# A change to a kernel

A Trainium2 kernel in Tile. Each change is traced through the code before it is run; then its result is given, and at the end why.

## The inputs

From the reference program:

~~~python
D_MODEL = 1024
BATCH = 1
SEQ = 256
DEPTH = 2
N_A_LAYERS = DEPTH // 2
N_B_LAYERS = DEPTH - N_A_LAYERS
D_SSM = D_MODEL
SSM_GROUP = 16
N_GROUPS = D_SSM // SSM_GROUP
STATE = 64
N_HEADS = 16
HEAD_DIM = 64
D_ATT = N_HEADS * HEAD_DIM
D_FF = 2816
CONV_W = 3
Q_BLOCK = 128
EPS = 1e-6
DT_MIN = 1e-3
DT_MAX = 1e-1
N_HEADS_A = 16
N_KV_A = 4
HEAD_DIM_A = 64
WINDOW = 128
N_HEADS_B = 8
KEY_DIM_B = 128
VAL_DIM_B = 128
CONV_K = 4
CHUNK = 64
NUM_BUCKETS = 32
MAX_DISTANCE = 128
DN_ALPHA = (2 * DEPTH) ** 0.25
DN_BETA = (8 * DEPTH) ** -0.25
LN_EPS = 1e-5
NORM_EPS = 1e-6
NEG_INF = -1e30
Q_A = N_HEADS_A * HEAD_DIM_A
KV_W = N_KV_A * HEAD_DIM_A
QK_B = N_HEADS_B * KEY_DIM_B
V_B = N_HEADS_B * VAL_DIM_B
CONV_CH = 2 * QK_B + V_B
SPLIT_SIZES = (Q_A, KV_W, KV_W, CONV_CH, N_HEADS_B, N_HEADS_B, V_B, 2 * D_MODEL)
N_IN = sum(SPLIT_SIZES)
SPLIT_POINTS = tuple(int(s) for s in np.cumsum(SPLIT_SIZES)[:-1])
_drawn_inputs = setup_inputs
def setup_inputs(seed=0):
    out = dict(first_inputs(seed))
    for name, value in second_inputs(seed + 1).items():
        if name != "x":
            out[name + "_2"] = value
    return out
def setup_inputs(seed=0):
    import zlib
    import numpy as np
    out = dict(_drawn_inputs(seed))
    spreads = {}
    factors = {'norm_mix': 5.139,
     'norm_ffn': 2.668,
     'norm_kv': 5.112,
     'norm_final': 2.723,
     'ssm_a_re': 8.0,
     'ssm_b_re': 3.231,
     'ssm_b_im': 3.204,
     'ssm_c_re': 3.255,
     'ssm_c_im': 3.207,
     'ffn_conv_b': 7.917,
     'dn_norm_g_2': 6.942,
     'sinks_2': 8.0,
     'rel_bias_2': 3.131}
    for name, (base, spread) in spreads.items():
        noise = np.random.default_rng([zlib.crc32(name.encode()), seed]).standard_normal(out[name].shape)
        drawn = base * np.exp(spread * noise) if base else spread * noise
        out[name] = __import__('jax').numpy.asarray(drawn.astype(out[name].dtype))
    for name, factor in factors.items():
        out[name] = (out[name] * factor).astype(out[name].dtype)
    return out
~~~

## The kernel

This version passes the check below. Parts that the changes do not touch are left out, as marked.

~~~python
from contextlib import ExitStack
import numpy as np
import concourse.bass as bass
import concourse.tile as tile
from concourse import mybir
from concourse._compat import with_exitstack
F32 = mybir.dt.float32
F32R = mybir.dt.float32r
AF = mybir.ActivationFunctionType
ALU = mybir.AluOpType
PSUM = bass.MemoryType.PSUM
P = 128
T = 256
# ... lines 14 to 20 left out
class Tensor:
# ... lines 22 to 27 left out
    def transpose(self, out, in_, ident):
        self.now += 0.11
        self.pe.transpose(out, in_, ident)
# ... lines 31 to 34 left out
        return self.want is None or self.want in self.c.done
# ... lines 36 to 53 left out
        elif fill and (want is None or want in c.done):
# ... lines 55 to 61 left out
class Core:
    def __init__(self, ctx, tc, I, O):
        self.tc, self.nc, self.I, self.O = tc, tc.nc, I, O
# ... lines 65 to 72 left out
        self.ident = self.const.tile([P, P], F32, name="ident")
        nc.sync.dma_start(out=self.ident, in_=I["ident"])
# ... lines 75 to 82 left out
    def pool(self, ctx, name, bufs, **kw):
        return ctx.enter_context(self.tc.tile_pool(name=name, bufs=bufs, **kw))
    def ps(self, *shape):
        b = self.psum.tile([P, 512], F32, name="ps")
        if not shape:
            return b
        n = int(np.prod(shape))
        names = "abc"[:len(shape)]
        return b[:, :n].rearrange(f"p ({' '.join(names)}) -> p {' '.join(names)}", **dict(zip(names, shape)))
    def weight_pools(self, ctx, raw, parts):
        self.raw, self.wp = self.pool(ctx, "raw", raw), self.pool(ctx, "wp", parts)
    def hold_pools(self, ctx, parts, raw=0):
# ... lines 95 to 99 left out
    def split(self, h, l, src, share=0):
        o = [self.nc.scalar.copy(out=h, in_=src).ins]
        n = src.shape[-1] - share
        for e, c in ((self.nc.vector, slice(0, n)), (self.nc.gpsimd, slice(n, None))):
            if c.start != src.shape[-1]:
                r = e.tensor_tensor(out=l[..., c], in0=src[..., c], in1=h.bitcast(F32)[..., c], op=ALU.subtract)
                o.append(r.ins)
# ... lines 107 to 116 left out
    def behind_norm(self):
        order = ExitStack()
        for ins in self.norm:
            order.enter_context(self.tc.issue_after(ins))
# ... lines 121 to 126 left out
    def cols(self, out, w, x):
        for k in range(KD):
            a = slice(k * P, (k + 1) * P)
            self.mm3(out, (w[0][:, a], w[1][:, a]), (x[0][:, k, :], x[1][:, k, :]), k == 0, k == KD - 1)
    def rows(self, acc, w, t, g, start, stop, halves=(0, 1)):
        s = slice(t * P, (t + 1) * P)
        for n in halves:
            a = slice(n * 512, n * 512 + 512)
            self.mm3(acc[2 * t + n], (g[0][:, s], g[1][:, s]), (w[0][:, a], w[1][:, a]), start, stop)
    def cols_steps(self, out, w, x):
        for k in range(KD):
            a = slice(k * P, (k + 1) * P)
# ... lines 139 to 141 left out
    def toks(self, out, ws, x, t):
        s = slice(t * P, (t + 1) * P)
        for k in range(KD):
            a = slice((k % 4) * T, (k % 4) * T + T)
# ... lines 146 to 172 left out
    def act(self, **kw):
        return self.nc.scalar.activation(**kw)
# ... lines 175 to 213 left out
    def rstd(self, ms, eps, scale=1.0):
        nc = self.nc
        v = self.tiny.tile([P, 1], F32, name="v")
        nc.gpsimd.tensor_scalar(out=v, in0=ms, scalar1=scale, scalar2=eps, op0=ALU.mult, op1=ALU.add)
# ... lines 218 to 224 left out
    def flip(self, hT, xn, t, halves=(0, 1)):
        for q in halves:
            ps = self.ps(4, P)
            for j in range(4):
                k = q * 4 + j
                self.pe.transpose(ps[:, j, :], xn[:, k * P:(k + 1) * P], self.ident)
            o = slice(q * 4, q * 4 + 4), slice(t * P, (t + 1) * P)
            self.norm = self.split(hT[0][:, o[0], o[1]], hT[1][:, o[0], o[1]], ps)
    def rms_stat(self, t, update=None):
        nc = self.nc
        ss = self.tiny.tile([P, 3], F32, name="ss")
        for i in range(2):
            s = slice(i * 512, (i + 1) * 512)
# ... lines 238 to 243 left out
    def rms(self, t, r, g, out=None):
        xn = self.nrm.tile([P, D], F32, name="xn") if out is None else out
        for i in range(2):
            s = slice(i * 512, (i + 1) * 512)
            o = self.nc.vector.scalar_tensor_tensor(out=xn[:, s], in0=self.x[:, t, s], scalar=r, in1=g[:, s],
                                                    op0=ALU.mult, op1=ALU.mult)
            self.norm = [o.ins]
        return xn
    def ln(self, t, acc, scale, g, b):
        nc, x = self.nc, self.x
        stt = nc.vector.scalar_tensor_tensor
        st = self.tiny.tile([P, 2, 6], F32, name="st")
        pre = self.nrm.tile([P, D], F32, name="xn")
        halves = [slice(i * 512, (i + 1) * 512) for i in range(2)]
        for i, s in enumerate(halves):
            stt(out=pre[:, s], in0=acc[i], scalar=scale, in1=x[:, t, s], op0=ALU.mult, op1=ALU.add)
# ... lines 260 to 263 left out
        for s in halves:
            stt(out=pre[:, s], in0=pre[:, s], scalar=mv[:, 0:1], in1=g[:, s], op0=ALU.subtract, op1=ALU.mult)
        for s in halves:
            self.norm = [stt(out=x[:, t, s], in0=pre[:, s], scalar=r, in1=b[:, s], op0=ALU.mult, op1=ALU.add).ins]
# ... lines 268 to 279 left out
    def conv_gate(self, cw, cb):
        nc = self.nc
        def gate(pool, ps, m):
            g = ps[:, 0, :]
            a = pool.tile([P, T], F32, name="cv")
            nc.scalar.activation(out=a, in_=g, func=AF.Copy, scale=cw[:, 2, m:m + 1])
# ... lines 286 to 292 left out
    def ffn(self, x, state, up, down, gate, tail, after):
        nc = self.nc
        with ExitStack() as ctx:
# ... lines 296 to 313 left out
            def turn():
                yield "first"
                yield HOP
                for m in range(2):
                    ps = self.ps(2, T)
                    for c in range(2):
                        for t in range(2):
                            self.pe.transpose(ps[:, c, t * P:(t + 1) * P], state[c][:, t, m * P:(m + 1) * P], self.ident)
                    gated(m, ps)
            def main():
                for m in range(2, MF + LAG):
# ... lines 325 to 332 left out
                    if j < 0:
                        continue
# ... lines 335 to 352 left out
NG, GC, NP = 64, 16, 64
# ... lines 354 to 368 left out
def ssm(c, yT, after):
    nc, I = c.nc, c.I
    V, S, G, PE = nc.vector, nc.scalar, nc.gpsimd, c.pe
    def tt(o, a, b, op, e=V):
        e.tensor_tensor(out=o, in0=a, in1=b, op=op)
        return o
    def stt(o, a, s, b, op0, op1):
        V.scalar_tensor_tensor(out=o, in0=a, scalar=s, in1=b, op0=op0, op1=op1)
        return o
    def ts(o, a, s1, s2, op0, op1=None):
        V.tensor_scalar(out=o, in0=a, scalar1=s1, scalar2=s2, op0=op0, **({} if op1 is None else dict(op1=op1)))
# ... lines 380 to 384 left out
    with ExitStack() as ctx:
        one = c.pool(ctx, "s1", 1)
# ... lines 387 to 400 left out
        row = c.pool(ctx, "row", 4)
        turn = one.tile([P, 2], F32, name="turn")
        turn_h, turn_l = (one.tile([P, NG], F32, name=n) for n in ("turnh", "turnl"))
        with ExitStack() as prep:
# ... lines 405 to 414 left out
            S.dma_start(out=ldt, in_=I["ssm_log_dt"])
            ar, ai = load(sm, "ssm_ar", NG, e=S), load(sm, "ssm_ai", NG, e=S)
            for t in range(2):
                for i in range(2):
                    s = slice(i * 512, i * 512 + 512)
# ... lines 420 to 423 left out
            G.memset(base, float(np.exp(1.0)))
            power = G.tensor_tensor(out=ldt, in0=base, in1=ldt, op=ALU.pow)
            dg = sm.tile([NG, NG], F32, name="dg")
            V.tensor_scalar(out=dg, in0=c.ident[:NG, :NG], scalar1=ldt, scalar2=None, op0=ALU.mult)
            on = sm.tile([NG, P], F32, name="on")
# ... lines 429 to 433 left out
            with c.tc.issue_after(power.ins):
                for tile_, lo, hi in ((m0, 1.0, 0.0), (m1, 0.0, 1.0), (sg, 1.0, -1.0)):
                    G.memset(tile_[0:NP], lo)
                    G.memset(tile_[NP:P], hi)
                for v, lo, hi in ((W[:, 0, 0], 1.0, 0.0), (W[:, 1, 0], 0.0, -1.0)):
                    G.memset(v[0:NP], lo)
                    G.memset(v[NP:P], hi)
                G.tensor_scalar(out=turn[:, :1], in0=sg, scalar1=TWO_PI, scalar2=0.0, op0=ALU.mult, op1=ALU.add)
                G.memset(turn[:, 1:], 0.5 * np.pi)
                for v in Sx + D8:
                    G.memset(v[:, :, 0:1], 0.0)
                for m in M:
                    G.memset(m, 0.0)
# ... lines 447 to 452 left out
            S.activation(out=hy, in_=ad, func=AF.Tanh, scale=0.5)
# ... lines 454 to 456 left out
            for part in (PI_A, PI_B, PI_C):
                th = stt(small(), k, -part, th, ALU.mult, ALU.add)
            ts(th, th, 3.1415925, -3.1415925, ALU.min, ALU.max)
            sn, sh = small(), small()
            S.activation(out=sn, in_=th, func=AF.Sin)
            S.activation(out=sh, in_=th, func=AF.Sin, scale=0.5)
            ts(dn, hy, -1.0, 1.0, ALU.mult, ALU.add)
            V.reciprocal(out=dn, in_=dn)
            stt(mag, hy, 1.0, dn, ALU.add, ALU.mult)
            cs = mul(sh, sh)
            ts(cs, cs, -2.0, 1.0, ALU.mult, ALU.add)
            l1 = small(3)
            tt(l1[:, 0], mag, cs, ALU.mult)
            tt(l1[:, 1], mag, sn, ALU.mult)
            ts(l1[:, 2], l1[:, 1], -1.0, None, ALU.mult)
            def square(l):
# ... lines 473 to 475 left out
                stt(o[:, 1], l[:, 0], 2.0, l[:, 1], ALU.mult, ALU.mult)
                stt(o[:, 2], l[:, 0], 2.0, l[:, 2], ALU.mult, ALU.mult)
                return o
            lr, li = l1[:, 0], l1[:, 1]
# ... lines 480 to 482 left out
            lm = ts(small(), lr, -1.0, None, ALU.add)
# ... lines 484 to 489 left out
            stt(Z[:, 0, 7], fr, m0, t0, ALU.mult, ALU.add)
            t1 = ts(small(), fi, m0, None, ALU.mult)
            stt(Z[:, 1, 7], fr, m1, t1, ALU.mult, ALU.subtract)
# ... lines 493 to 495 left out
            def step(R, src, dst, n, l, e=V):
                sh_ = [P, 2, n, NG]
                ta, tb = (v[:, :, :n] for v in (tmp[:2] if R is Z else tmp[2:]))
                tt(ta, R[:, :, src], l[:, None, 0:1].to_broadcast(sh_), ALU.mult, e)
                tt(tb, R[:, ::-1, src], l[:, 1:3, None].to_broadcast(sh_), ALU.mult, e)
                tt(R[:, :, dst], ta, tb, ALU.add, e)
            l2 = square(l1)
            l4 = square(l2)
            for n, l in ((1, l1), (2, l2), (4, l4)):
                step(Z, slice(8 - n, 8), slice(8 - 2 * n, 8 - n), n, l)
            for n, l in ((1, l1), (2, l2), (4, l4)):
                step(W, slice(0, n), slice(n, 2 * n), n, l, G if WP_[0] else V)
            step(W, slice(4, 5), slice(8, 9), 1, l4, G if WP_[0] else V)
# ... lines 509 to 514 left out
            for part in (PI_A, PI_B, PI_C):
                t8 = stt(small(), k8, -part, t8, ALU.mult, ALU.add)
# ... lines 517 to 520 left out
        def turns(q):
            g = slice(q * EG, (q + 1) * EG)
            sh_ = [P, EG, NC]
            a, b, r = (eb.tile([P, EG, NC], F32, name=n) for n in ("ea", "eb", "er"))
            wide = lambda v: v[:, g, None].to_broadcast(sh_)
            cc = count[:, None, :].to_broadcast(sh_)
# ... lines 527 to 534 left out
            S.activation(out=Es[:, g], in_=a, func=AF.Sin, scale=turn[:, :1])
            S.activation(out=a, in_=a, func=AF.Abs)
            S.activation(out=Er[:, g], in_=a, func=AF.Sin, scale=-TWO_PI, bias=turn[:, 1:])
# ... lines 538 to 542 left out
        def inputs(kt):
            w = c.unit(I["ssm_w_in"][kt], SH_I)
            pu = c.ps(T)
            yield from c.cols_steps(pu, w, hx)
            S.copy(out=uT[:, kt, :], in_=pu)
            c.done.add(f"u{kt}")
        def regroup(kt):
            yield f"u{kt}"
            yield HS
            uc = row.tile([NC, 8, TS, GC], F32, name="row")
            ut = uT[:, kt, :].rearrange("p (c t) -> p t c", t=TS)
            for hf in range(2):
                pt = c.ps(4, P)
                for t in range(4):
                    PE.transpose(pt[:NC, t, :], ut[:, hf * 4 + t, :], c.ident)
                S.copy(out=uc[:, :, hf * 4:hf * 4 + 4, :].rearrange("c g t h -> c t g h"),
                       in_=pt[:NC].rearrange("c t (g h) -> c t g h", g=8))
            yield HS
            pq = c.ps(8, NC)
            for g in range(8):
                PE.transpose(pq[:, g, :], uc[:, g].rearrange("c t h -> c (t h)"), c.ident[:NC, :NC])
            S.copy(out=U[:, kt], in_=pq)
            c.done.add(f"U{kt}")
        f2 = lambda v: v.rearrange("p g c -> p (g c)")
        def group(kt):
            if kt < SL:
                yield BEGIN + kt * SPACE - PE.now
            gs = slice(kt * 8, kt * 8 + 8)
            pb = {n: load(par, n, 8, GC, src=I["ssm_" + n][kt]) for n in ("b_re", "b_im", "c_re", "c_im")}
            out = []
            for R, n, x, y, pool, name in ((Z, TS, "b_re", "b_im", q3, "gt"), (W, TS + 1, "c_re", "c_im", cq, "ca")):
# ... lines 574 to 576 left out
                f = lambda i: R[:, i, :, gs].rearrange("p k g -> p g k")[:, :, :, None].to_broadcast(sh_)
                h = lambda v: pb[v][:, :, None, :].to_broadcast(sh_)
                tt(o, f(0), h(x), ALU.mult)
                tt(p, f(1), h(y), ALU.mult, G)
                add = (G if R is W and kt >= GADD else V).tensor_tensor(out=o, in0=o, in1=p, op=ALU.add).ins
                last = last if R is W and kt >= GADD else add
                out.append(o)
            gt, ca = out
            with c.tc.issue_after(last):
                for q in TURNS.get(kt, ()):
                    turns(q)
            if kt == GATE:
# ... lines 589 to 591 left out
            kr = row.tile([GC, 8, P], F32, name="row")
            for hf in range(2):
                hs = slice(hf * 4, hf * 4 + 4)
                pt = c.ps(4, P)
                for g in range(4):
                    PE.transpose(pt[:, g, :], gt[:, hf * 4 + g].rearrange("p t h -> p (t h)"), c.ident)
                S.copy(out=gT[:, hs, :], in_=pt)
            yield 0.1
            for hf in range(2):
                hs = slice(hf * 4, hf * 4 + 4)
                pt = c.ps(4, P)
                for g in range(4):
                    gi = hf * 4 + g
                    PE.matmul(pt[:GC, g, :], lhsT=gt[:, gi, TS - 1, :], rhs=ca[:, gi, :TS, :], start=True, stop=True)
                S.copy(out=kr[:, hs, :], in_=pt[:GC])
            m, sx, d8 = M[kt % SL], Sx[kt % SL], D8[kt % SL]
# ... lines 608 to 610 left out
            yield f"U{kt}"
            yield HS
            pv = c.ps(8, NC)
            for g in range(8):
                PE.matmul(pv[:, g, :], lhsT=gT[:, g, :], rhs=U[:, kt, g, :], start=True, stop=True)
            v = q1.tile([P, 8, NC], F32, name="v")
            S.copy(out=v, in_=pv)
            S.copy(out=d8[:, :, 1:], in_=r8[:, gs, None].to_broadcast([P, 8, NC - 1]))
# ... lines 619 to 637 left out
            ys = row.tile([NC, TS, 8, GC], F32, name="row")
            for hf in range(2):
                hs = slice(hf * 4, hf * 4 + 4)
                py = c.ps(4, P)
                for g in range(4):
                    gi = hf * 4 + g
                    PE.matmul(py[:NC, g, :], lhsT=U[:, kt, gi, :], rhs=m[:, gi, :], start=True, stop=False)
                    PE.matmul(py[:NC, g, :], lhsT=sx[:, gi, :], rhs=ca[:, gi, 1:, :], start=False, stop=True)
                S.copy(out=ys[:, :, hs, :].rearrange("c t g h -> c g t h"),
# ... lines 647 to 649 left out
            for t in range(TS):
                PE.transpose(pz[:, t, :], ys[:, t].rearrange("c g h -> c (g h)"), c.ident[:NC, :NC])
            pre = q1.tile([P, NC, TS], F32, name="pre")
            stt(pre, uT[:, kt, :].rearrange("p (c t) -> p c t", t=TS), dsk[:, kt:kt + 1],
                pz.rearrange("p t c -> p c t"), ALU.mult, ALU.add)
            y = pre.rearrange("p c t -> p (c t)")
            S.activation(out=y, in_=y, func=AF.Gelu_apprx_tanh)
            c.split(yT[0][:, kt, :], yT[1][:, kt, :], y)
            c.done.add(f"y{kt}")
        weave(c, [[group(kt) for kt in range(n, KD, SL)] for n in range(SL)] + [[regroup(kt) for kt in range(KD)]],
              [inputs(kt) for kt in range(KD)] + after)
class Glu:
# ... lines 662 to 669 left out
    def gate(self, t, acc):
        for i in range(2):
            self.c.act(out=self.th[:, t, i * 512:i * 512 + 512], in_=acc[i], func=AF.Tanh, scale=0.5)
        yield 0
    def run(self, tail, after):
        c = self.c
        stt = c.nc.vector.scalar_tensor_tensor
        with ExitStack() as ctx:
            c.hold_pools(ctx, 4, 2)
            self.th = th = c.pool(ctx, "glu", 1).tile([P, 2, D], F32, name="th")
            def prod(t, acc):
                def update(i, s):
                    stt(out=th[:, t, s], in0=th[:, t, s], scalar=1.0, in1=acc[i], op0=ALU.add, op1=ALU.mult)
                    stt(out=c.x[:, t, s], in0=th[:, t, s], scalar=0.5, in1=c.x[:, t, s], op0=ALU.mult, op1=ALU.add)
# ... lines 684 to 690 left out
def stick_breaking(c, hk, state, place_q, g_q, oT, after):
    nc, I = c.nc, c.I
    V, S, PE = nc.vector, nc.scalar, c.pe
    c.done = {"in0", "in1"}
    B = P + 1
    with ExitStack() as ctx:
        one = c.pool(ctx, "a1", 1)
# ... lines 698 to 702 left out
        before = one.tile([P, P], F32, name="before")
# ... lines 704 to 713 left out
        def keys(m):
            w = c.unit(I["kv_w_k"][m], SH_S)
            pk = c.ps(T)
            yield from c.cols_steps(pk, w, xk)
            S.copy(out=kT[:, m, :], in_=pk)
# ... lines 719 to 726 left out
        def query(m):
# ... lines 728 to 731 left out
            S.activation(out=qs[m], in_=pq, func=AF.Copy, scale=0.125)
            c.done.add(f"k{m}")
        def value(n, p):
            S.activation(out=v[:, :, n * T:n * T + T], in_=p, func=AF.Copy, scale=0.5)
# ... lines 736 to 745 left out
        def head(i):
            m, r = i // 2, slice(i % 2 * 64, i % 2 * 64 + 64)
            f = slice(i * 64, i * 64 + 64)
# ... lines 749 to 755 left out
            c.act(out=th[:, :, :P], in_=z, func=AF.Tanh, scale=0.5)
            diag = th[:, 0:3:2, :P]
            V.tensor_tensor(out=diag, in0=diag, in1=before[:, None, :].to_broadcast([P, 2, P]), op=ALU.min)
            a = wk.tile([P, 3 * B], F32, name="a")
            V.tensor_scalar(out=a, in0=flat, scalar1=-0.5, scalar2=0.5, op0=ALU.mult, op1=ALU.add)
            run = wk.tile([P, 3 * B + 1], F32, name="run")
            V.tensor_tensor_scan(out=run[:, 3 * B - 1::-1], data0=a[:, ::-1], data1=begin[:, ::-1], initial=1.0,
                                 op0=ALU.mult, op1=ALU.add)
            w = a[:, :3 * P].rearrange("p (b k) -> p b k", k=P)
            V.scalar_tensor_tensor(out=w, in0=th[:, :, :P], scalar=1.0,
                                   in1=run[:, 1:].rearrange("p (b k) -> p b k", k=B)[:, :, :P],
                                   op0=ALU.add, op1=ALU.mult)
            yield 4 * HOP
            pt = c.ps(3, P)
            for b in range(3):
                PE.transpose(pt[:, b], w[:, b], c.ident)
            wt = run[:, :3 * P].rearrange("p (b k) -> p b k", k=P)
            S.copy(out=wt, in_=pt)
            yield f"v{m // 2}"
            yield HOP
            if m not in po:
                po[m] = c.ps(T)
            PE.matmul(po[m][r, :P], lhsT=v[:, 0, f], rhs=wt[:, 0], start=True, stop=True)
            PE.matmul(po[m][r, P:], lhsT=v[:, 0, f], rhs=wt[:, 1], start=True, stop=False)
            PE.matmul(po[m][r, P:], lhsT=v[:, 1, f], rhs=wt[:, 2], start=False, stop=True)
            left[m] -= 1
            if left[m] == 0:
                c.split(oT[0][:, m, :], oT[1][:, m, :], po[m])
                c.done.add(f"o{m}")
        pair = lambda m: (keys(m), query(m))
        fill = [first(), keys(0), turn(), keys(1), query(0), query(1), *pair(2), *pair(3), *pair(4), *pair(5),
                *pair(6), *pair(7), values(2), values(3)]
        weave(c, [[head(i) for i in range(n, 16, LANES)] for n in range(LANES)], fill + after, drain=True)
CH = 64
NH = 8
NHH = NH // 2
NEG = -1e30
# ... lines 793 to 802 stand in the diff
SH_G = SH_B = SH_Z = 640
SH_S = 0
HOP = 2.4
def hybrid(c, i, hT, state, place):
    nc, I = c.nc, c.I
    V, S, G, PE = nc.vector, nc.scalar, nc.gpsimd, c.pe
    W = lambda n: I["w_in_2_" + n][i]
    tt = lambda o, a, b, op, e=V: e.tensor_tensor(out=o, in0=a, in1=b, op=op)
    stt = lambda o, a, s, b, op0, op1, e=V: e.scalar_tensor_tensor(out=o, in0=a, scalar=s, in1=b, op0=op0, op1=op1)
    c.done = {"in0", "in1"}
    hx = c.ktiles(hT)
    late = []
    hop = lambda n=1: n * (HM2 if late else HM)
    with ExitStack() as ctx:
        one = c.pool(ctx, "m1", 1)
        small = c.pool(ctx, "mu", 4)
        pools = {n: c.pool(ctx, "m" + n, b) for n, b in (("k2", K2), ("k1", K1), ("keep1", KE1), ("keep2", KE2))}
        def tile_(kind, *sh, part=P):
            n = int(np.prod(sh))
            names = "abcd"[:len(sh)]
            t = pools[kind].tile([P, 512 if kind[-1] == "2" else 256], F32, name=kind)[:part, :n]
            return t.rearrange(f"p ({' '.join(names)}) -> p {' '.join(names)}", **dict(zip(names, sh)))
        k2 = lambda *sh, part=P: tile_("k2", *sh, part=part)
        k1 = lambda *sh, part=P: tile_("k1", *sh, part=part)
        keep2 = lambda *sh: tile_("keep2", *sh)
        keep1 = lambda *sh: tile_("keep1", *sh)
        col = lambda n, *sh, part=P: one.tile([part, *sh], F32, name=n)
        dtb = col("dtb", 1)
        nc.sync.dma_start(out=dtb, in_=I["dt_bias_2"][i])
        alog = col("alog", 2, part=NHH)
        nc.sync.dma_start(out=alog, in_=I["a_log_2"][i])
        cw = col("cw", 4, 24)
        nc.sync.dma_start(out=cw, in_=I["conv_w_2"][i])
        sel, cut, msk, lev, bd = c.mixer_consts
        sink = col("sink", 16)
        nc.sync.dma_start(out=sink, in_=I["sinks_2"][i].partition_broadcast(P))
# ... lines 839 to 845 stand in the diff
        full = [col(f"full{n}", 2, P) for n in range(LH)]
        for v in full:
            G.memset(v[:CH, :, CH:], 0.0)
            G.memset(v[CH:, :, :CH], 0.0)
        kq, bv, LA, zs, qa, ka, ca, gb, oT, eg, kf, T16, vT = ({} for _ in range(13))
        def betas():
            c.act(out=alog, in_=alog, func=AF.Exp)
            w = c.unit(W("bd"))
            pb = c.ps(T)
# ... lines 855 to 869 stand in the diff
            w = c.unit(W("qkv")[src], SH_C[f])
            p = c.ps(T)
            yield from c.cols_steps(p, w, hx)
            a = k1(T)
            S.activation(out=a, in_=p, func=AF.Copy, scale=cw[:, 3, src:src + 1])
            for d in (1, 2, 3):
                stt(a[:, d:], p[:, :T - d], cw[:, 3 - d, src:src + 1], a[:, d:], ALU.mult, ALU.add)
            h = k1(T)
            c.act(out=h, in_=a, func=AF.Tanh, scale=0.5)
            if n == 2:
                stt(h, h, 1.0, a, ALU.add, ALU.mult)
                return h
            if n == 1:
                kq[m] = keep2(2, T)
            stt(kq[m][:, 1 - n], h, 1.0, a, ALU.add, ALU.mult)
        def v_flip(m):
            yield f"vT{m}"
            yield hop(2)
            h = vT.pop(m)
            pt = c.ps(2, P)
            for t in range(2):
                PE.transpose(pt[:, t, :], h[:, t * P:(t + 1) * P], c.ident)
            bv[m] = keep1(2, P)
            stt(bv[m], pt, 0.5, bcol[:, m // NHH, :, m % NHH, None].to_broadcast([P, 2, P]), ALU.mult, ALU.mult)
            c.done.add(f"v{m}")
        def conv_half(f):
            heads = range(f * NHH, f * NHH + NHH)
            for n in (1, 0):
                for m in heads:
                    yield from conv(f, n, m)
            c.done.add(f"kq{f}")
            if f == 0:
                beta_cols()
            for m in heads:
                vT[m] = yield from conv(f, 2, m)
                c.done.add(f"vT{m}")
        def plain(src, dst, scale):
# ... lines 907 to 909 left out
            S.activation(out=dst, in_=p, func=AF.Copy, scale=scale)
        def qkv_a():
# ... lines 912 to 917 left out
            S.copy(out=ka["v"], in_=p)
# ... lines 919 to 930 left out
        def z_done(n, p):
            h = k2(2, T)
            c.act(out=h, in_=p, func=AF.Tanh, scale=0.5)
            o = zs[n] = keep2(2, T)
            stt(o, h, 1.0, p, ALU.add, ALU.mult)
            v = lambda a: a.rearrange("p t (h d) -> p (t h) d", d=P)
            tt(v(o), v(o), dng[:, None, :].to_broadcast([P, 4, P]), ALU.mult)
            c.done.add(f"z{n}")
        def gates(side, dst):
            late.append(side)
            for m in range(KD):
# ... lines 942 to 945 left out
                c.act(out=dst[m], in_=p, func=AF.Tanh, scale=0.5)
# ... lines 947 to 952 left out
        def branch_a():
            yield "windows"
            yield from branch(0, c.ktiles(yaT), lambda m, p: stt(ca[m], ca[m], 1.0, p, ALU.add, ALU.mult))
        left = set(range(KD))
        def window(j):
# ... lines 958 to 960 left out
            cuts = ((0, slice(0, P)), (1, slice(P, 3 * P)))
            pr = []
            for e, h in enumerate(heads):
                bias = k2(3 * P)
# ... lines 965 to 969 left out
            for e, h in enumerate(heads):
                r = slice(e * 64, e * 64 + 64)
# ... lines 972 to 975 left out
                for b, a in cuts:
                    V.tensor_tensor_reduce(out=p[:, a], in0=s[:, a], in1=p[:, a], op0=ALU.add, op1=ALU.max,
                                           scale=1.0, scalar=sink[:, h:h + 1], accum_out=mx[:, e, b:b + 1])
# ... lines 979 to 981 left out
            for e, h in enumerate(heads):
                for b, a in cuts:
                    c.act(out=pr[e][:, a], in_=pr[e][:, a], func=AF.Exp, bias=nm[:, e, b:b + 1],
                          accum_out=sm[:, e, b:b + 1])
                V.tensor_scalar(out=es[:, e], in0=nm[:, e], scalar1=sink[:, h:h + 1], scalar2=None, op0=ALU.add)
            c.act(out=es, in_=es, func=AF.Exp)
            tt(sm, sm, es, ALU.add)
            V.reciprocal(out=sm, in_=sm)
            yield hop(2)
            for e in range(2):
                pt = c.ps(3, P)
                for b in range(3):
                    PE.transpose(pt[:, b, :], pr[e][:, b * P:(b + 1) * P], c.ident)
                S.copy(out=pr[e], in_=pt.rearrange("p b q -> p (b q)"))
                yield hop()
            ot = k1(2, 2, CH)
            o = c.ps(2, 2, CH)
            for e in range(2):
                f = slice((2 * kp + e) * 64, (2 * kp + e) * 64 + 64)
                va = ka["v"]
                PE.matmul(o[:, 0, e], lhsT=pr[e][:, 0 * P:1 * P], rhs=va[:, 0, f], start=True, stop=True)
                PE.matmul(o[:, 1, e], lhsT=pr[e][:, 1 * P:2 * P], rhs=va[:, 0, f], start=True, stop=False)
                PE.matmul(o[:, 1, e], lhsT=pr[e][:, 2 * P:3 * P], rhs=va[:, 1, f], start=False, stop=True)
            tt(ot, o, sm.rearrange("p e b -> p b e")[:, :, :, None].to_broadcast([P, 2, 2, CH]), ALU.mult)
            yield hop()
            pt = c.ps(2, P)
            for b in range(2):
                PE.transpose(pt[:, b, :], ot[:, b].rearrange("p e d -> p (e d)"), c.ident)
            c.split(yaT[0][:, j, :], yaT[1][:, j, :], pt.rearrange("p b q -> p (b q)"))
            left.discard(j)
            if not left:
                c.done.add("windows")
        def prep(f):
            yield f"kq{f}"
            pss = c.ps(2, T)
            sq = []
            for h in range(NHH):
                sq.append(k2(2, T))
                S.activation(out=sq[h], in_=kq[f * NHH + h], func=AF.Square)
            yield hop()
# ... lines 1022 to 1035 stand in the diff
            ra, rb = k2(2, T, part=NHH), k2(2, T, part=NHH)
            stt(ra[:, 0], lr[:, 0], -0.5, gc, ALU.mult, ALU.subtract)
            stt(ra[:, 1], lr[:, 1], -0.5, gc, ALU.mult, ALU.add)
            V.tensor_scalar(out=ra[:, 1], in0=ra[:, 1], scalar1=float(-0.5 * np.log(P)), scalar2=None, op0=ALU.add)
            rows, d_eg = c.dram(NHH, 2, 2 * T), c.dram(NHH, T // CH)
            for e in range(2):
                G.dma_start(out=rows[:, e, :T], in_=ra.rearrange("h k (t e j) -> h (k t) e j", e=2, j=CH)[:, :, e])
            G.dma_start(out=rows[:, :, T:], in_=ra[:, 1:].to_broadcast([NHH, 2, T]))
            stt(rb[:, 0], lr[:, 0], -0.5, gc, ALU.mult, ALU.add)
            n4 = lambda a: a.rearrange("p (n s) -> p n s", s=CH)
            gl = n4(gc)[:, :, CH - 1:CH]
            tt(n4(rb[:, 1]), n4(ra[:, 0]), gl.to_broadcast([NHH, T // CH, CH]), ALU.add)
            egl = c.tiny.tile([NHH, T // CH], F32, name="egl")
            c.act(out=egl, in_=gl[:, :, 0], func=AF.Exp)
            G.dma_start(out=d_eg, in_=egl)
            eg[f] = col(f"eg{f}", NHH, T // CH)
            G.dma_start(out=eg[f], in_=d_eg.partition_broadcast(P))
            rbs = []
            def load_row(h):
                rbs.append(k2(2 * T))
                G.dma_start(out=rbs[h], in_=rows[h, :, None].to_broadcast([2, CH, 2 * T]))
            load_row(0)
            load_row(1)
            yield hop(5)
            cols = col(f"cols{f}", 3, 2, NHH)
            pt = c.ps(3, 2, NHH)
            for n, r in enumerate((ra[:, 0], rb[:, 0], rb[:, 1])):
                for t in range(2):
                    PE.transpose(pt[:, n, t, :], r[:, t * P:(t + 1) * P], c.ident[:NHH, :NHH])
            V.tensor_copy(out=cols, in_=pt)
            kf[f] = col(f"kf{f}", 2, 2, NHH)
            c.act(out=kf[f], in_=cols[:, 1:3], func=AF.Exp)
            tt(kf[f][:, 0], kf[f][:, 0], bcol[:, f], ALU.mult)
            lc = col(f"lc{f}", NHH, 2, 16)
            for h in range(NHH):
# ... lines 1071 to 1075 left out
                x = k1(2, 2, CH)
                tt(x, rb_[:, :T].rearrange("p (k t j) -> p k t j", k=2, t=2), msk[:, :, None].to_broadcast([P, 2, 2, CH]),
                   ALU.add)
                for k in range(2):
                    for t in range(2):
                        c.act(out=x[:, k, t], in_=x[:, k, t], func=AF.Exp, bias=cols[:, 1 - k, t, h:h + 1])
                c.act(out=rb_[:, T:], in_=rb_[:, T:], func=AF.Exp)
                yield hop()
                pg = c.ps(2, 2, CH)
                for n in range(4):
                    t, r, s = n // 2, slice(n % 2 * CH, n % 2 * CH + CH), slice(n * CH, n * CH + CH)
                    PE.matmul(pg[r, t], lhsT=a[:, 0, s], rhs=a[:, :, s], start=True, stop=True)
                tt(a[:, 1], a[:, 1], rb_[:, T:], ALU.mult)
                LA[m] = keep1(2, 2, CH)
                for t in range(2):
                    stt(LA[m][:, 0, t], pg[:, t, 0], bcol[:, f, t, h:h + 1], x[:, 0, t], ALU.mult, ALU.mult)
                tt(LA[m][:, 1], pg[:, :, 1], x[:, 1], ALU.mult)
                y = k1(2, 4, 16)
                tt(y, LA[m][:, 0].rearrange("p t (b j) -> p t b j", j=16), bd[:, None].to_broadcast([P, 2, 4, 16]), ALU.mult)
                V.tensor_reduce(out=lc[:, h], in_=y.rearrange("p t b j -> p t j b"), op=ALU.add,
                                axis=mybir.AxisListType.X)
            d_l, d_t = c.dram(2 * NHH, 8, 16, 16), c.dram(2, 2 * NHH, 8, 16, 16)
            G.dma_start(out=d_l.rearrange("t b i j -> (b i) t j"), in_=lc.rearrange("p h t j -> p (h t) j"))
            ni = 16 * NHH
            li = col("li", 16, 16, part=ni)
            G.dma_start(out=li, in_=d_l.rearrange("t b i j -> (t b) i j"))
            ti = k2(2, 16, 16, part=ni)
            G.dma_start(out=ti[:, 0], in_=I["eye16"])
            for j in range(15):
                n, w = 15 - j, j + 1
                u = small.tile([ni, 64], F32, name="u")[:, :n * w].rearrange("p (a b) -> p a b", b=w)
                tt(u, li[:, j + 1:, j:j + 1].to_broadcast([ni, n, w]), ti[:, 0, j:j + 1, :w].to_broadcast([ni, n, w]),
                   ALU.mult, G)
                tt(ti[:, 0, j + 1:, :w], ti[:, 0, j + 1:, :w], u, ALU.subtract, G)
            G.tensor_scalar(out=ti[:, 1].rearrange("p a b -> p b a"), in0=ti[:, 0], scalar1=1.0, scalar2=0.0,
                            op0=ALU.mult, op1=ALU.add)
            G.dma_start(out=d_t.rearrange("s t b i j -> (t b) s i j"), in_=ti)
            T16[f] = col(f"T16{f}", 2 * NHH, 2, 16)
            for s in range(2):
                G.dma_start(out=T16[f][:, :, s], in_=d_t[s].rearrange("t b i j -> (b i) t j"))
            yield PREP
            c.done.add(f"prep{f}")
        def head(f, h):
            yield f"prep{f}"
            m = f * NHH + h
            a, la = kq[m], LA[m]
            D = k1(2, 2, CH)
            o = tt(D.rearrange("p t s (b j) -> p (t s) b j", j=16),
                   T16[f][:, 2 * h:2 * h + 2].rearrange("p t s j -> p (t s) j")[:, :, None].to_broadcast([P, 4, 4, 16]),
                   bd[:, None].to_broadcast([P, 4, 4, 16]), ALU.mult)
            c.tc.keep_in_program_order(o)
            L = k1(2, 2, CH)
            tt(L, la[:, None, 0].to_broadcast([P, 2, 2, CH]), lev[:, :, None].to_broadcast([P, 2, 2, CH]), ALU.mult)
            chunks = [(n // 2, slice(n % 2 * CH, n % 2 * CH + CH)) for n in range(4)]
            yield hop()
            py = c.ps(2, CH)
            for t, r in chunks:
                PE.matmul(py[r, t], lhsT=L[r, 0, t], rhs=D[r, t, 1], start=True, stop=True)
            Y = k1(2, CH)
            S.copy(out=Y, in_=py)
            pt = c.ps(2, P)
            for t in range(2):
                PE.transpose(pt[:, t, :], a[:, 0, t * P:(t + 1) * P], c.ident)
            kt = k2(2, 2, P)
            for t in range(2):
                for n in range(2):
                    S.activation(out=kt[:, n, t], in_=pt[:, t], func=AF.Copy, scale=kf[f][:, n, t, h:h + 1])
            yield hop()
            pd = c.ps(2, 2, CH)
            for t, r in chunks:
                PE.matmul(pd[r, t, 0], lhsT=Y[r, t], rhs=D[r, t, 0], start=True, stop=True)
                PE.matmul(pd[r, t, 1], lhsT=D[r, t, 0], rhs=Y[r, t], start=True, stop=True)
            tt(D, D, pd, ALU.subtract)
            yield hop()
            py = c.ps(2, CH)
            for t, r in chunks:
                PE.matmul(py[r, t], lhsT=L[r, 1, t], rhs=D[r, t, 1], start=True, stop=True)
            S.copy(out=Y, in_=py)
            yield hop()
            pd = c.ps(2, CH)
            for t, r in chunks:
                PE.matmul(pd[r, t], lhsT=D[r, t, 0], rhs=Y[r, t], start=True, stop=True)
            TT = full[m % LH]
            for r in (slice(0, CH), slice(CH, P)):
                tt(TT[r, :, r], D[r, :, 1], pd[r], ALU.subtract)
            yield f"v{m}"
            yield hop()
            pu = c.ps(2, 2, P)
            for t in range(2):
                PE.matmul(pu[:, 0, t], lhsT=TT[:, t], rhs=bv[m][:, t], start=True, stop=True)
                PE.matmul(pu[:, 1, t], lhsT=kt[:, 0, t], rhs=TT[:, t], start=True, stop=True)
            uw = k2(2, 2, P)
            S.copy(out=uw, in_=pu)
            yield hop()
            po = c.ps(2, P)
            st = None
            for n in range(4):
                t, r = n // 2, slice((n % 2) * CH, (n % 2) * CH + CH)
                vn = uw[r, 0, t]
                if st is not None:
                    ps = c.ps(P)
                    PE.matmul(ps[r], lhsT=uw[:, 1, t, r], rhs=st, start=True, stop=True)
                    tt(vn, vn, ps[r], ALU.subtract)
                    yield hop()
                so = st
                if n < 3:
                    ps = c.ps(P)
                    PE.matmul(ps, lhsT=kt[r, 1, t], rhs=vn, start=True, stop=True)
                    st = k1(P)
                    if so is None:
                        V.tensor_copy(out=st, in_=ps)
                    else:
                        stt(st, so, eg[f][:, h, n:n + 1], ps, ALU.mult, ALU.add)
                PE.matmul(po[r, t], lhsT=la[r, 1, t], rhs=vn, start=True, stop=so is None)
# ... lines 1190 to 1193 left out
            ob = k1(2, P)
            for t in range(2):
                S.activation(out=ob[:, t], in_=po[:, t], func=AF.Square, accum_out=ss[:, t:t + 1])
            G.tensor_scalar(out=ss, in0=ss, scalar1=1.0 / P, scalar2=EPS, op0=ALU.mult, op1=ALU.add)
            G.tensor_tensor(out=ss, in0=ss, in1=c.mhalf.to_broadcast([P, 2]), op=ALU.pow)
            yield f"z{m // 2}"
            q = slice((h % 2) * P, (h % 2) * P + P)
            for t in range(2):
                stt(ob[:, t], po[:, t], ss[:, t:t + 1], zs[m // 2][:, t, q], ALU.mult, ALU.mult)
            yield hop(2)
            pt = c.ps(2, P)
            for t in range(2):
                PE.transpose(pt[:, t, :], ob[:, t], c.ident)
            o = keep2(2, T).bitcast(F32R)
            oT[m] = o[:, 0], o[:, 1]
            c.split(o[:, 0], o[:, 1], pt.rearrange("p b q -> p (b q)"))
        weave(c,
              [[prep(0)] * (n == 0) + [head(m // NHH, m % NHH) for m in range(n, NH, LH)] for n in range(LH)] +
# ... lines 1212 to 1218 left out
        def gate_b(m, p):
            stt(gb[m], gb[m], 1.0, p, ALU.add, ALU.mult)
            tt(gb[m], gb[m], ca[m], ALU.add)
            c.split(cT[0][:, m], cT[1][:, m], gb[m])
        for _ in branch(1, [oT[m] for m in range(NH)], gate_b):
            pass
    return cT
def mixer_inputs(c, pool):
    nc, I = c.nc, c.I
    def const(name, *sh, part=P):
        t = pool.tile([part, *sh], F32, name=name)
        nc.gpsimd.dma_start(out=t, in_=I[name])
        return t
    c.mixer_consts = (const("sel", NHH, NHH), const("cut", T, part=NHH), const("masks", 2, CH),
                      const("levels", 2, CH), const("blocks", 4, 16))
    with ExitStack() as ctx:
        one = c.pool(ctx, "rb", 1)
        rb = one.tile([32, 16], F32, name="rb")
        nc.gpsimd.dma_start(out=rb, in_=I["rel_bias_2"])
        hot = one.tile([32, 3 * P], F32, name="hot")
        nc.gpsimd.dma_start(out=hot, in_=I["buckets"])
        neg = one.tile([16, 3 * P], F32, name="neg")
        nc.gpsimd.dma_start(out=neg, in_=I["band"])
        yield
        ps = c.ps(3 * P)
        c.pe.matmul(ps[:16], lhsT=rb, rhs=hot, start=True, stop=True)
        nc.vector.tensor_tensor(out=neg, in0=neg, in1=ps[:16], op=ALU.add)
        ext = c.dram(16, 3 * P)
        c.d_bias = c.dram(16, P, 3 * P)
        nc.gpsimd.dma_start(out=ext, in_=neg)
        for h in range(0, 16, 4):
            nc.gpsimd.dma_start(out=c.d_bias[h:h + 4], in_=ext[h:h + 4, None, :].to_broadcast([4, P, 3 * P]))
@with_exitstack
def build(ctx, tc, I, O, stages):
    c = Core(ctx, tc, I, O)
    nc = tc.nc
    ctx.enter_context(tc.manual_schedule(engines={mybir.EngineType.PE}))
    c.weight_pools(ctx, WR, WP)
    hT = swish = None
    if "ssm" in stages:
        yT = c.pair(0)
        swish = Glu(c, yT)
        ssm(c, yT, [swish.ahead()])
    c.x = x = c.pool(ctx, "x", 1).tile([P, 2, D], F32, name="x")
    for t in range(2):
        nc.sync.dma_start(out=x[:, t], in_=I["x"][t * P:(t + 1) * P])
    c.hp.append(c.pool(ctx, "h1", 1))
    second = "second" in stages or "mix" in stages or "sw" in stages
    if second:
        c.aside = mixer_inputs(c, c.pool(ctx, "mixc", 1))
        if "ffn0" not in stages:
            list(c.aside)
    plan = []
    for i in range(2):
        ffn = lambda j, i=i: ([I["ffn_w13_2_0"][i, j // 2, s] for s in range(2)], "ffn", i, j)
        plan += [ffn(0), ([I["w_in_2_z"][i, n] for n in range(2)], "mix", i, 1), ffn(2)]
    plan = plan if "second" in stages else plan[1:3] if "mix" in stages else plan[:1] if "sw" in stages else []
    def ahead(n, hT):
        return c.ahead(hT, plan[n][0]) if n < len(plan) else ([], iter(()))
    with ExitStack() as cn:
        c.norm_pools(cn)
        c.taps = c.pool(cn, "taps", 1)
        hT, state = first_block(c, swish, stages, lambda hT: ahead(0, hT))
        if hT is None:
            hT = c.pair(0)
            c.done = {"in0", "in1"}
            for t in range(2):
                c.flip(hT, x[:, t, :], t)
            state, go = ahead(0, hT)
            weave(c, [], [go], drain=True)
    place = 0
    for n, (_, kind, i, j) in enumerate(plan):
        if kind == "mix":
# ... lines 1292 to 1318 left out
    nc, I, x = c.nc, c.I, c.x
# ... lines 1320 to 1408 left out
def layout(inp):
# ... lines 1410 to 1412 left out
    o["ident"] = np.eye(P, dtype=np.float32)
    o["swap"] = np.roll(o["ident"], NP, axis=0)
# ... lines 1415 to 1450 left out
    for f in range(2):
        h = slice(f * NHH, f * NHH + NHH)
# ... lines 1453 to 1463 left out
    row, column = np.arange(P)[:, None] % CH, np.arange(CH)[None]
# ... lines 1465 to 1475 left out
    far = exact + (np.log(n / np.float32(exact)) / np.float32(np.log(128 / exact)) * np.float32(exact)).astype(np.int32)
# ... lines 1477 to 1483 left out
def kernel(**inputs):
# ... lines 1485 to 1487 left out
    arrays, I = {}, {}
    for name, v in layout(inputs).items():
        v = np.ascontiguousarray(v)
        arrays[f"in_{name}_dram"] = v
        I[name] = nc.dram_tensor(f"in_{name}_dram", v.shape, mybir.dt.from_np(v.dtype), kind="ExternalInput").ap()
# ... lines 1493 to 1497 left out
~~~

## The check

Each version is built for the chip and then run in the instruction-level simulator with its race detector on. The run must end, and the outputs must be finite and agree with the reference within bounds. A version can fail by a data race, a semaphore race, a deadlock, NaN or inf, wrong values, a read of memory that it has not written, or a refusal by the build. The simulator fills memory that was never written with NaN and refuses most reads of bytes that still belong to an earlier tile. Tile gives a tile its slot at its first write; tiles of one tag take their slots in the order in which the code first writes them, while other ready work may be reordered; a deadlock over slots is found when the kernel is built. The race detector takes semaphore waits and drains, with what follows from them, as order. Queue order serves between TensorE's matmuls and transposes, except in the row-tile case below; on another engine it does not order a compute instruction's write after an earlier compute instruction's read, whatever the distance. It also counts as data races, when nothing orders them, two engines on one PSUM bank and 32-partition quadrant, reads included; two matmuls from different row tiles of one tiling mode into one bank and quadrant; and two Pool instructions in which different Q7 cores both read or both write the same 16 partitions, the cores being counted from each operand's start partition. A wait on an engine's compute instruction covers its earlier compute instructions. Most reads of SBUF or PSUM bytes last written under another tensor's name are refused, padding included.

## Change 1, to the kernel above

~~~diff
--- before.py
+++ after.py
@@ -793,10 +793,10 @@
 LANES = 5
 PREP = 42
 WR, WP = 3, 5
-HM = 2.0
+HM = 2.8
 HM2 = 2.0
-K2, K1, KE2, KE1 = 13, 10, 12, 27
-LH = 2
+K2, K1, KE2, KE1 = 13, 18, 12, 26
+LH = 3
 LW = 2
 SH_C = (512, 256)
 SH_QA = 512
@@ -839,7 +839,7 @@
         dng = col("dng", P)
         nc.sync.dma_start(out=dng, in_=I["dn_norm_g_2"][i].partition_broadcast(P))
         V.tensor_scalar(out=dng, in0=dng, scalar1=0.5, scalar2=None, op0=ALU.mult)
-        beta = [col(f"beta{h}", T, part=NHH) for h in range(2)]
+        beta = col("beta", T)
         sp = [col(f"sp{h}", T, part=NHH) for h in range(2)]
         bcol = col("bcol", 2, 2, NHH)
         yaT = c.pair(place)
@@ -855,15 +855,16 @@
             yield from c.cols_steps(pb, w, hx)
             for f in range(2):
                 r = slice(64 * f, 64 * f + NHH)
-                c.act(out=beta[f], in_=pb[r], func=AF.Tanh, scale=0.5)
-                V.tensor_scalar(out=beta[f], in0=beta[f], scalar1=0.5, scalar2=0.5, op0=ALU.mult, op1=ALU.add)
+                c.act(out=beta[r], in_=pb[r], func=AF.Tanh, scale=0.5)
+                V.tensor_scalar(out=beta[r], in0=beta[r], scalar1=0.5, scalar2=0.5, op0=ALU.mult, op1=ALU.add)
                 r = slice(64 * f + 32, 64 * f + 32 + NHH)
                 S.activation(out=sp[f], in_=pb[r], func=AF.Identity, bias=dtb[r])
         def beta_cols():
             pt = c.ps(2, 2, NHH)
             for f in range(2):
+                r = slice(64 * f, 64 * f + NHH)
                 for t in range(2):
-                    PE.transpose(pt[:, f, t, :], beta[f][:, t * P:(t + 1) * P], c.ident[:NHH, :NHH])
+                    PE.transpose(pt[:, f, t, :], beta[r, t * P:(t + 1) * P], c.ident[r, r])
             V.tensor_copy(out=bcol, in_=pt)
         def conv(f, n, m):
             src = n * NH + m
@@ -1022,14 +1023,15 @@
             for h in range(NHH):
                 PE.matmul(pss[:NHH], lhsT=sel[:, h, :], rhs=sq[h], start=h == 0, stop=h == NHH - 1)
                 yield 0.4
-            lr = col("lr", 3, T, part=NHH)
-            V.tensor_scalar(out=lr[:, :2], in0=pss[:NHH], scalar1=4e-6, scalar2=None, op0=ALU.add)
-            S.activation(out=lr[:, 2], in_=sp[f], func=AF.Abs)
-            c.act(out=lr[:, 2], in_=lr[:, 2], func=AF.Exp, scale=-1.0)
-            V.tensor_scalar(out=lr[:, 2], in0=lr[:, 2], scalar1=1.0, scalar2=None, op0=ALU.add)
+            lr, l1 = k2(2, T, part=NHH), k1(T, part=NHH)
+            V.tensor_scalar(out=lr, in0=pss[:NHH], scalar1=4e-6, scalar2=None, op0=ALU.add)
+            S.activation(out=l1, in_=sp[f], func=AF.Abs)
+            c.act(out=l1, in_=l1, func=AF.Exp, scale=-1.0)
+            V.tensor_scalar(out=l1, in0=l1, scalar1=1.0, scalar2=None, op0=ALU.add)
+            c.act(out=l1, in_=l1, func=AF.Ln)
             c.act(out=lr, in_=lr, func=AF.Ln)
             g = k1(T, part=NHH)
-            stt(g, sp[f], 0.0, lr[:, 2], ALU.max, ALU.add)
+            stt(g, sp[f], 0.0, l1, ALU.max, ALU.add)
             V.tensor_scalar(out=g, in0=g, scalar1=alog[:, f:f + 1], scalar2=-1.0, op0=ALU.mult, op1=ALU.mult)
             gc = k1(T, part=NHH)
             V.tensor_tensor_scan(out=gc, data0=cut, data1=g, initial=0.0, op0=ALU.mult, op1=ALU.add)
~~~

### Trace

1. The diff, hunk by hunk.
- Constants: `HM` 2.0 to 2.8; `K1` 10 to 18 slots; `KE1` 27 to 26; `LH` 2 to 3, so three head lanes and three `full` tiles.
- `beta`: two tiles `[NHH, T]` become one tile `[128, T]`.
- `betas`: the Tanh and the affine step write `beta[r]`, partitions 0–3 and 64–67.
- `beta_cols`: transposes read `beta[r, ...]` and `c.ident[r, r]`, writing `pt[:, f, t, :]` in one PSUM tile.
- `prep`: `lr` moves from `col` `[4, 3, 256]` to a `k2` tile `[4, 2, 256]`; the third row becomes `l1`, a `k1` tile with its own `Ln`.

2. SBUF growth per partition. A `k1` or `keep1` slot is 256 × 4 = 1 KiB. `K1` adds 8 KiB, `KE1` frees 1 KiB, `full2` adds 1 KiB, merging `beta` frees 1 KiB, and removing the `lr` column frees 3 KiB. Net growth is 4 KiB. The other allocations are left out, so the total cannot be formed.

3. Who writes `beta` before it is read? Trip f=0: `r = slice(0, 4)`; ScalarE writes `beta[0:4]` from `pb[0:4]`, and VectorE rewrites it in place. Trip f=1: the same on 64:68. Input and output start on partitions 0 and 64, quadrant starts. `beta_cols` reads `beta[0:4, 0:128]`, `[0:4, 128:256]`, `[64:68, 0:128]`, `[64:68, 128:256]`, all written. Partitions 4–63 and 68–127 are never read. The only printed reader outside `betas` is `beta_cols`; later code uses `bcol`.

4. Values of the transposes. For f=1, `c.ident[64:68, 64:68]` is a 4×4 identity block of `np.eye(P)`, loaded at the start. Both SBUF operands start at partition 64, so their row positions agree, as the Trainium skill's page "TensorE: Matmul & The Clock Gate" requires: the row of the tile position is taken from the operands' start partition, at 0/32/64/96. The output `[128, 4]` starts at partition 0. Operands are legal and the values equal the old ones.

5. Placement in PSUM. `pt = c.ps(2, 2, NHH)` takes `self.psum.tile([P, 512], F32)`, one 2 KiB bank, and views its first 16 columns. The four transposes:
- f=0, t=0: columns 0–3, partitions 0–127, K=4 rows from partition 0.
- f=0, t=1: columns 4–7, row position 0.
- f=1, t=0: columns 8–11, row position 64.
- f=1, t=1: columns 12–15, row position 64.
All four have the same shapes (K=4, 128 output partitions), so one tiling mode. All four write all four quadrants of the same bank.

6. Is the pair (f=0, t=1) and (f=1, t=0) ordered? They are issued back to back: no `yield`, no reader and no other engine's instruction lies between them; `V.tensor_copy(out=bcol, in_=pt)` comes only after both loops. Columns are disjoint, so no data dependency joins them. The f=1 transpose waits on VectorE's write of `beta[64:68]`, which does not follow from the f=0 transposes. Tile gives two TensorE instructions queue order only. Before the change every transpose used `beta[f]` at partition 0 and `c.ident[:NHH, :NHH]`, a single row tile, where queue order sufficed. The Trainium skill's page "PSUM — Partial Sum Buffer" states that different row tiles may not access one bank at the same time, that software must synchronise them, and that at very narrow outputs the collision can be silent. The check counts two matmuls of different row tiles of one tiling mode into one bank and quadrant as a race when nothing orders them, and a transpose is a matmul. The suspicion holds.

7. Contrast with the passing code in `head`. `PE.matmul(py[r, t], lhsT=L[r, 0, t], rhs=D[r, t, 1], ...)` also alternates rows 0 and 64, but the output is `py[r]`: row tile 0 writes quadrants 0–1 and row tile 64 writes quadrants 2–3, so no bank and quadrant is shared. In `beta_cols` the output is `pt[:, ...]`, every quadrant, so that escape is absent.

8. The `prep` hunk. `lr` `[4, 2, 256]` fills a 512-wide `k2` slot; `pss[:NHH]` has the same shape, and the first `tensor_scalar` writes all of it before `Ln`. `l1` is fully written by `Abs`, then Exp, +1, Ln: log(1 + exp(−|sp|)), finite, as before. `stt(g, sp[f], 0.0, l1, ...)` has both SBUF inputs at partition 0. Later reads use `lr[:, 0]` and `lr[:, 1]` only; no `lr[:, 2]` remains in the printed lines. The two adjacent `Ln` activations touch different tiles.

9. Slots. `k2` stays at 13. In `prep` the four `sq` tiles are released by the `pss` matmuls before `lr` is written; `lr` lives until `stt(rb[:, 0], lr[:, 0], ...)`, beside `ra` and `rb`. A third head lane adds `kt` and `uw`. `k1` grows by 8 for a lane's `D`, `L`, `Y`, `st`, `ob`. `keep1` holds `LA`, `bv` and unprinted tiles in 26 slots. The `weave` lists and those allocations are left out, so a slot deadlock cannot be decided.

10. `full[m % LH]` with `LH = 3`: lane 0 runs heads 0, 3, 6, lane 1 runs 1, 4, 7, lane 2 runs 2, 5, so `m % 3` equals the lane. Each lane owns its tile, and `for v in full` zeroes the off-diagonal blocks of all three. Head 3 writes `TT` after head 0's `pu` matmuls read it, a dependency on one tile that Tile orders with a semaphore. PSUM use rises with a third `po` held; the pool size is left out. `HM` changes the delays that the tasks yield to `weave`, and so the order in which it steps them.

11. Weighing. Space and slot deadlock would be met at build time but are only possible and rest on unprinted lines. The printed lines show one fault on every schedule: in `beta_cols`, run when `conv_half(0)` finishes its keys and queries, transposes from row tiles 0 and 64 write the same bank on all quadrants with queue order alone between them. The forecast is a data race reported there as a PSUM bank conflict.

Verdict before the run: it fails with a data race (chance of passing: 10 in 100).

### Result

The version failed with a data race.

~~~text
PsumBankConflict: PSUM bank conflict (core 0): PE WRITE(ps_10387) and the earlier PE WRITE(ps_10387) both use PSUM bank 3, partitions 0-31, and nothing orders them: the earlier instruction is PE instruction #6124 and engine PE is only synchronized with PE instructions through #6002. PSUM collision: two Tensor Engine matmuls from different row tiles (stationary operands at SBUF partitions 0 and 64, tiling mode 32x128) write the same PSUM bank quadrant (partitions 0-127 and 0-127) without ordering. The PE array runs different row tiles of one tiling mode concurrently; on trn2 this is NRT error 1004 (PSUM_COLLISION) at 4 or more fp32 columns per matmul and silently wrong sums at 1-2 columns.
Prior Instruction I-10389 :  PE Matmult out=[dt.float32@ps_10387_set+4:[[512, 128], [1, 4]]] in=[dt.float32@ident_67_set:[[128, 4], [1, 4]], dt.float32@beta_9936_set+128:[[256, 4], [1, 128]]] start_tensor_calc=True stop_tensor_calc=True is_transpose=True tile_size=(32, 128) tile_position=(0, 0) 
Current Instruction I-10390 :  PE Matmult out=[dt.float32@ps_10387_set+8:[[512, 128], [1, 4]]] in=[dt.float32@ident_67_set+8256:[[128, 4], [1, 4]], dt.float32@beta_9936_set+16384:[[256, 4], [1, 128]]] start_tensor_calc=True stop_tensor_calc=True is_transpose=True tile_size=(32, 128) tile_position=(64, 0) 
~~~

## Trying a fix

Steps 5 and 6 found it: I-10389 is the f=0, t=1 transpose (`+4`, tile position (0, 0)) and I-10390 the f=1, t=0 one (`+8`, (64, 0)), both in `ps_10387`, bank 3. A repair can give each row tile its own bank. No other printed place has the slip.

~~~diff
--- before.py
+++ after.py
@@ -861,10 +861,10 @@
                 S.activation(out=sp[f], in_=pb[r], func=AF.Identity, bias=dtb[r])
         def beta_cols():
-            pt = c.ps(2, 2, NHH)
             for f in range(2):
+                pt = c.ps(2, NHH)
                 r = slice(64 * f, 64 * f + NHH)
                 for t in range(2):
-                    PE.transpose(pt[:, f, t, :], beta[r, t * P:(t + 1) * P], c.ident[r, r])
-            V.tensor_copy(out=bcol, in_=pt)
+                    PE.transpose(pt[:, t, :], beta[r, t * P:(t + 1) * P], c.ident[r, r])
+                V.tensor_copy(out=bcol[:, f], in_=pt)
         def conv(f, n, m):
             src = n * NH + m
~~~

Each `pt` now takes transposes of one row tile only, and two live PSUM tiles never share a bank; a reused bank is entered only after its last reader. The two copies fill both halves of `bcol`. One more PSUM tile is taken, released by its copy, so a deadlock is unlikely. The build of the failing version already got past slot placement, but the simulation may have stopped early, so a later race among the three head lanes could still show. Chance of passing: 85 in 100.

The patched version passed the check.

The run confirms that the patched version passes the whole check, though it was not run on a chip. The patch cures the fault: each row tile writes its own PSUM tile, with no ordering added between the two row tiles. It keeps all of the change and gives up only the single copy into `bcol`, now two, and one bank shared by both halves. No run tested another hunk alone.

## Why change 1 failed

The rule stands in the message and in the Trainium skill's page "PSUM — Partial Sum Buffer": different row tiles of one tiling mode may not write one bank and quadrant at the same time, and software must order them. Before the change both halves of `beta` started at partition 0, one row tile, where queue order served. A chip would be harmed too (not run): at 4 fp32 columns per matmul, page and message both give error 1004.

The trace in hindsight. The forecast was right. Steps 5 and 6 decided it and named the reported pair, (f=0, t=1) and (f=1, t=0), with columns 4–7 and 8–11. Step 2 recounts to 8 − 1 + 1 − 1 − 3 = 4 KiB. The doubts of steps 2, 9 and 10 over SBUF space, slots and PSUM rested on left-out lines; the version was built and ran, so neither space nor a slot deadlock stopped it. The first run ended in the race and left the values of step 8 open; the patched version passed with that hunk in place, so its outputs agreed with the reference within bounds. No second fault showed.

To carry over. When a change moves matmul or transpose operands to another start partition (0 to 64), list the row tile, bank and quadrants of each neighbouring TensorE write. Queue order alone does not order different row tiles of one tiling mode writing one PSUM bank on the same quadrants, even at disjoint columns.
